# A change to a kernel

A Trainium2 kernel in raw Bass. Each change is traced through the code before it is run; then its result is given, and at the end why.

## The inputs

From the reference program:

~~~python
D_MODEL = 1024
BATCH = 1
SEQ = 512
DEPTH = 2
N_MIXERS = 3
GRID_W = 64
EPS = 1e-6
N_HEADS = 16
HEAD_DIM = D_MODEL // N_HEADS
N_KV_HEADS = 4
Q_BLOCK = 128
ROPE_THETA = 10000.0
HY_ORDER = 2
HY_EMB_DIM = 33
HY_FILTER_WIDTH = 64
HY_FAST_DECAY = 0.3
HY_SLOW_DECAY = 1.5
HY_TARGET = 1e-2
S5_GROUP = 16
S5_GROUPS = D_MODEL // S5_GROUP
S5_STATE = 64
S5_DT_MIN = 1e-3
S5_DT_MAX = 1e-1
D_FF = 2816
DEPTH_2 = 1
HEAD_DIM_2 = 64
N_HEADS_SWA = D_MODEL // (2 * HEAD_DIM_2)
N_KV_SWA = max(1, N_HEADS_SWA // 4)
N_HEADS_FOX = D_MODEL // (2 * HEAD_DIM_2)
WINDOW = 128
BLOCK = 128
D_FF_2 = ((8 * D_MODEL // 3 + 127) // 128) * 128
CONV_WIDTH = 3
NEG = -1e30
Q_A = N_HEADS_SWA * HEAD_DIM_2
KV_A = N_KV_SWA * HEAD_DIM_2
Q_B = N_HEADS_FOX * HEAD_DIM_2
F_B = N_HEADS_FOX
D_IN = Q_A + 2 * KV_A + 3 * Q_B + F_B
D_MIX = Q_A + Q_B
_drawn_inputs = setup_inputs
def setup_inputs(seed=0):
    out = dict(first_inputs(seed))
    for name, value in second_inputs(seed + 1).items():
        if name != "x":
            out[name + "_2"] = value
    return out
def setup_inputs(seed=0):
    import zlib
    import numpy as np
    out = dict(_drawn_inputs(seed))
    spreads = {}
    factors = {'norm1_g': 4.119,
     'norm2_g': 6.176,
     'final_g': 2.676,
     'attn_q_gain': 8.0,
     'attn_k_gain': 8.0,
     'hy_conv_b': 4.703,
     'hy_f_b1': 4.968,
     'hy_f_b2': 3.024,
     'hy_f_freq': 8.0,
     'ffn_conv_b': 8.0,
     'g_attn_2': 6.253,
     'sinks_2': 198.89,
     'g_mlp_2': 3.548,
     'conv_b_2': 8.0}
    for name, (base, spread) in spreads.items():
        noise = np.random.default_rng([zlib.crc32(name.encode()), seed]).standard_normal(out[name].shape)
        drawn = base * np.exp(spread * noise) if base else spread * noise
        out[name] = __import__('jax').numpy.asarray(drawn.astype(out[name].dtype))
    for name, factor in factors.items():
        out[name] = (out[name] * factor).astype(out[name].dtype)
    return out
~~~

## The kernel

This version passes the check below. Parts that the changes do not touch are left out, as marked.

~~~python
import math
import concourse.bass as bass
import numpy as np
from concourse import mybir
from concourse.alu_op_type import AluOpType as ALU
F32 = mybir.dt.float32
F32R = mybir.dt.float32r
ACT = mybir.ActivationFunctionType
AX = mybir.AxisListType
P = 128
L = 512
D = 1024
# ... lines 13 to 19 left out
HEADS = 16
# ... lines 21 to 31 left out
CH = 256
# ... lines 33 to 98 left out
def build_program(nc, A, C, out):
# ... lines 100 to 109 left out
    TRIPLE = 3 * D
    ADA0 = (TOP - 3 * TRIPLE * 4) // 32 * 32
# ... lines 112 to 122 left out
    (ident, ones, eps_col, vec, mod, gsc, silu_c, head_mean, swap_m, gain_cols, fcols, rms_cols, rstd_cols,
     mxs, nmx, sums, recs, es, bf_col, sink_b, nrm_cols, fg2, fgs) = region(
        CONST0,
        ("ident", [P, P], F32), ("ones", [P, 32], F32), ("eps_col", [P, 1], F32),
        ("vec", [P, VECTOR_ROWS], F32), ("mod", [P, 3, 6 * KT], F32), ("gsc", [P, 3, 2, KT], F32),
        ("silu_c", [P, 2, KT], F32), ("head_mean", [P, 2], F32), ("swap_m", [P, P], F32),
# ... lines 129 to 138 left out
    ada_raw = [at(f"ada_raw{i}", ADA0 + i * TRIPLE * 4, [P, TRIPLE]) for i in range(2)]
    ada_acc = at("ada_acc", ADA0 + 2 * TRIPLE * 4, [P, TRIPLE])
    bank = [nc.alloc_psum_tensor(f"bank{i}", [P, 512], F32) for i in range(8)]
# ... lines 142 to 199 left out
    def sems(prefix, names):
        return {n: sem(f"{prefix}_{n}") for n in names.split()}
    raw_in = [sem("raw_in0"), sem("raw_in1")]
    raw_done, hi_done, used = sem("raw_done"), sem("hi_done"), sem("units_used")
    ada_in = [sem("ada_in0"), sem("ada_in1")]
    ada_st, ada_mm, ada_ev = sem("ada_steps"), sem("ada_sums"), sem("ada_mods")
# ... lines 206 to 223 left out
    def split_hi(act, r, s, it, n):
# ... lines 225 to 236 left out
    def over(eng, n, body):
# ... lines 238 to 242 left out
        elif pairs == 1:
# ... lines 244 to 258 left out
    for name, units, n_el, weights in (
            [("tk", 2, UNIT, False), ("qkv", 6, UNIT, True), ("wo", 4, UNIT, True)]
            + [(f"{k}0_{h}", FH if k == "up" else KT, UNIT if k == "up" else FH * P, True) for h in (0, 1) for k in ("up", "dn")]
            + [("hyin", 12, UNIT, True), ("td", 2, UNIT, False), ("spec", ORDERS * NCH, UNIT, False), ("hyout", 4, UNIT, True)]
            + [(f"{k}1_{h}", FH if k == "up" else KT, UNIT if k == "up" else FH * P, True) for h in (0, 1) for k in ("up", "dn")]
            + [("win", 9, UNIT, True), ("wout", 4, UNIT, True)]
            + [(f"{k}2_{h}", FH if k == "up" else KT, UNIT if k == "up" else FH * P, True) for h in (0, 1) for k in ("up", "dn")]):
# ... lines 266 to 268 left out
    def cols2(w, c0, it_step, it, c1=None):
        src = w.rearrange("(k p) n -> p k n", p=P)
        def parts(slot):
            v = slot[:].rearrange("p (k n) -> p k n", k=KT)
            if c1 is None:
                return [(v[:, k:k + KT // 2, :], src[:, k:k + KT // 2, bass.ds(c0 + it_step * it, 2 * P)])
                        for k in (0, KT // 2)]
            return [(v[:, :, 0:P], src[:, :, bass.ds(c0 + it_step * it, P)]),
                    (v[:, :, P:2 * P], src[:, :, bass.ds(c1 + it_step * it, P)])]
        return parts
    def down_parts(w, half, c, it):
        src = w[half * FH * P:(half + 1) * FH * P, :].rearrange("(k p) n -> p k n", p=P)
        def parts(slot):
            v = slot[:, :FH * P].rearrange("p (k n) -> p k n", k=FH)
            return [(v[:, a:b, :], src[:, a:b, bass.ds(c * P + 2 * P * it, P)]) for a, b in ((0, 6), (6, FH))]
        return parts
    def slot_w(s):
        return (whi[s % 2][:].rearrange("p (k n) -> p k n", k=KT), wlo[s % 2][:].rearrange("p (k n) -> p k n", k=KT))
    def slot_d(s):
        return tuple(w[s % 2][:, :FH * P].rearrange("p (k n) -> p k n", k=FH) for w in (whi, wlo))
    def col(name, i):
        return vec[:, COL[name] + i:COL[name] + i + 1]
    def dcol(name, i, it, step):
        if isinstance(it, int):
            return col(name, i + step * it)
        return vec[:, bass.ds(COL[name] + i + step * it, 1)]
    def tile_of(t, i, it, step, sl=slice(None)):
        if isinstance(it, int):
            return t[:, i + step * it, sl]
        return t[:, bass.ds(i + step * it, 1), sl].rearrange("p a n -> p (a n)")
    def ada_source(T, c, it):
        w = A["ada_w"][T // 2] if T < 4 else A["w_ada_2"]
        return w[bass.ds(c * P + 2 * P * it, P), (T % 2) * TRIPLE:(T % 2 + 1) * TRIPLE]
    def ada_load_one(pool, T, c, it):
        if c >= 2:
            pool.wait_ge(ada_st, 9 * T + c + 2 * it)
        elif T:
# ... lines 306 to 311 stand in the diff
        if norm:
            norm.pool_zero(pool)
        with pool.Fori(0, KT // 2 - 1) as it:
            for c in range(2):
# ... lines 316 to 325 stand in the diff
        which = T // 4
        s = silu_c[:, which, c:c + 1] if isinstance(it, int) else silu_c[:, which, bass.ds(c + 2 * it, 1)]
        nc.vector.scalar_tensor_tensor(ada_acc[:], ada_raw[c % 2][:], s, ada_acc[:], ALU.mult, ALU.add)\
          .then_inc(ada_st, 1)
    def ada_sum(pe, T):
        pe.wait_ge(ada_st, 9 * T + 9)
        for j in range(6):
            last = nc.tensor.matmul(bank[6 + j // 3][32 * (j % 3):32 * (j % 3) + 32, :], ones[:],
                                    ada_acc[:, j * 512:(j + 1) * 512], start=True, stop=True)
        last.then_inc(ada_mm, 1)
    def ada_evict(dve, T):
        dve.wait_ge(ada_mm, T + 1)
        for b in range(2):
            nc.vector.tensor_copy(ada_row[:, b], bank[6 + b][0:96, :]).then_inc(ada_ro, 1)
    def ada_spread(queue, T):
        for b in range(2):
            queue.wait_ge(ada_ro, 2 * T + b + 1)
            for a in range(3):
                r = 12 * b + 4 * a
                queue.dma_start(ada_rows[r:r + 4, :], ada_row[32 * a:32 * a + 1, b].rearrange("p (q c) -> p q c", c=P))\
                    .then_inc(ada_sd if T else ada_sd0, 16)
    def ada_turn(pe, T):
        pe.wait_ge(ada_sd if T else ada_sd0, 16 * 6 * max(T, 1))
        nc.tensor.transpose(bank[6][:, 0:3 * KT], ada_rows[:], ident[0:3 * KT, 0:3 * KT]).then_inc(ada_tr, 1)
    def ada_mods(dve, T):
        dve.wait_ge(ada_tr, T + 1)
        b, h = T // 2, T % 2
        bias = COL["ada_b"] + T * 3 * KT if T < 4 else COL["b_ada_2"] + h * 3 * KT
        gain = (COL["norm1_g"] if h == 0 else COL["norm2_g"]) + b * KT if b < 2 else \
            COL["g_attn_2"] if h == 0 else COL["g_mlp_2"]
        m = mod[:, b, h * 3 * KT:(h + 1) * 3 * KT]
        nc.vector.tensor_tensor(m, bank[6][:, 0:3 * KT], vec[:, bias:bias + 3 * KT], ALU.add).then_inc(ada_ev, 1)
        dve.wait_ge(ada_ev, 2 * T + 1)
        nc.vector.scalar_tensor_tensor(gsc[:, b, h, :], m[:, KT:2 * KT], 1.0, vec[:, gain:gain + KT],
                                       ALU.add, ALU.mult).then_inc(ada_ev, 1)
# ... lines 361 to 375 left out
    SMALL = [(ident[:], C["identity"]), (head_mean[:], C["head_mean"]), (swap_m[:], C["swap"]),
# ... lines 377 to 407 left out
    def prep_dve(dve):
        dve.wait_ge(prep["trans"], 1)
        nc.vector.tensor_copy(vec[:, 0:4 * P], bank[4][:, 0:4 * P])
        nc.vector.tensor_copy(vec[:, 4 * P:VECTOR_ROWS], bank[5][:, 0:VECTOR_ROWS - 4 * P]).then_inc(prep["cols"], 1)
    def prep_pe(pe):
        pe.wait_ge(prep["vecs"], 16 * len(vec_pieces))
        pe.wait_ge(prep["consts"], 16 * len(SMALL))
        for t in range(PT_TILES):
            n = min(P, VECTOR_ROWS - t * P)
            last = nc.tensor.transpose(bank[4 + t // 4][:, (t % 4) * P:(t % 4) * P + n], vec_raw[0:n, t, :], ident[0:n, 0:n])
        last.then_inc(prep["trans"], 1)
    def silu_act(act):
        act.wait_ge(prep["cols"], 2)
        nc.scalar.activation(silu_c[:].rearrange("p a k -> p (a k)"), vec[:, COL["c"]:COL["c"] + 2 * KT], ACT.Silu)\
# ... lines 422 to 427 left out
    def sin_dve(dve):
        n = 0
        for i in range(2):
            dve.wait_ge(sn["pe"], i + 1)
            for step in range(6):
                if n:
                    dve.wait_ge(sn["chain"], n)
                if step == 0:
                    if i:
                        dve.wait_ge(sn["act"], i)
                    ins = nc.vector.tensor_scalar(arg[:], bank[i][0:FW, :], fcols[:, i:i + 1], fcols[:, 2:3], ALU.add, ALU.mult)
                elif step == 1:
                    ins = nc.vector.tensor_scalar(turns[:], arg[:], 1.0 / TWO_PI, ROUND, ALU.mult, ALU.add)
                elif step == 2:
                    ins = nc.vector.tensor_scalar(turns[:], turns[:], ROUND, None, ALU.subtract)
                elif step == 3:
                    ins = nc.vector.scalar_tensor_tensor(arg[:], turns[:], -TWO_PI_HI, arg[:], ALU.mult, ALU.add)
                elif step == 4:
                    ins = nc.vector.scalar_tensor_tensor(arg[:], turns[:], -TWO_PI_LO, arg[:], ALU.mult, ALU.add)
# ... lines 447 to 463 left out
    def tables_dve(dve, name, hi, lo, before, parts=(0, 1)):
# ... lines 465 to 486 left out
    def norm_row_mm(pe, g):
# ... lines 488 to 490 left out
        for b in range(4):
            ins = nc.tensor.transpose(bank[6][:, b * P:(b + 1) * P], nrm_cols[:, b:b + 1].broadcast_to([P, P]), ident[:])
        ins.then_inc(fl["nbt"], 1)
    def spectra_mm(pe, g, part, k):
# ... lines 495 to 498 left out
        for t in range(LT):
            if k == 0:
                pe.wait_ge(fl["mlo" if part else "plo"], LT * g + t + 1)
            ks = slice(k * P, (k + 1) * P)
# ... lines 503 to 505 left out
    def filter_pe(pe):
# ... lines 507 to 515 left out
        for g in range(GROUPS):
            for part in range(2):
                for k in range(LT):
# ... lines 519 to 522 left out
                    if nxt is not None and g + 1 < GROUPS:
# ... lines 524 to 527 left out
    def filter_dve(dve):
# ... lines 529 to 541 left out
        def asum_(n):
            dve.wait_ge(fl["as_"], n + 1)
            if n >= 2:
                dve.wait_ge(fl["nmm"], n - 1)
            nc.vector.tensor_tensor(asum[:, n % 2], afwd[:], abwd[:], ALU.add).then_inc(fl["fa"], 1)
        def lo(n, part):
            dve.wait_ge(fl["mhi" if part else "phi"], n + 1)
            src, h, l_ = ((sum_f, sum_h, sum_l), (dif_f, dif_h, dif_l))[part]
            nc.vector.tensor_tensor(l_[:, n % LT], src[:, n % LT], h[:, n % LT].bitcast(F32), ALU.subtract)\
              .then_inc(fl["mlo" if part else "plo"], 1)
        def rec(g):
            dve.wait_ge(fl["nmm"], LT * (g + 1))
            nc.vector.reciprocal(nrm_cols[:], bank[7][:, 0:4]).then_inc(fl["nrec"], 1)
            dve.wait_ge(fl["nrec"], 2 * g + 1)
            nc.vector.tensor_scalar(nrm_cols[:], nrm_cols[:], 1.0 / L, None, ALU.mult).then_inc(fl["nrec"], 1)
        def ev(g, part, k):
            e = 8 * g + 4 * part + k
            dve.wait_ge(fl["sp"], e + 1)
            dve.wait_ge(fl["nrow"], g + 1)
            if e >= 2:
                dve.wait_ge(fl_st[e % 2], 16 * (e // 2))
            nc.vector.tensor_tensor(spec_out[:, e % 2], bank[4 + e % 2][:], rn_row[:], ALU.mult).then_inc(fl["ev"], 1)
        dve.wait_ge(fl["in"], 32)
        for n in range(LT):
            fb(n)
            if n:
                asum_(n - 1)
        tables_dve(dve, "tk", tk_h, tk_l, 0)
        asum_(LT - 1)
        for n in range(LT):
            lo(n, 0)
# ... lines 573 to 579 stand in the diff
            for t in range(LT):
                lo(LT * g + t, 1)
            ev(g, 0, 0)
            if more:
                fb(m)
            ev(g, 0, 1)
            if more:
                fb(m + 1)
                asum_(m)
            ev(g, 0, 2)
            ada_step(dve, 0, 2 * g, 0)
            if more:
                asum_(m + 1)
            ev(g, 0, 3)
            if more:
                fb(m + 2)
            ev(g, 1, 0)
            if more:
                fb(m + 3)
                asum_(m + 2)
            ev(g, 1, 1)
            if more:
                asum_(m + 3)
                for t in range(LT):
                    lo(m + t, 0)
            ev(g, 1, 2)
            if more:
                rec(g + 1)
            ada_step(dve, 0, 2 * g + 1, 0)
# ... lines 609 to 640 left out
    def filter_pool(pool):
        for n in range(GROUPS * LT):
# ... lines 643 to 647 left out
            nc.gpsimd.tensor_tensor(sum_f[:, t], fwd[:, n % 2], bwd[:, n % 2], ALU.add)
# ... lines 649 to 656 left out
            sp.wait_ge(fl["ev"], e + 1)
            if e == 8 * (GROUPS - 1):
                xload_sp(sp)
            sp.dma_start(spectra[o, 2 * dh:2 * dh + 2, :, k, part, :].rearrange("q p c -> p q c"),
                         spec_out[:, e % 2].rearrange("p (q c) -> p q c", q=2)).then_inc(fl_st[e % 2], 16)
    def xload_sp(sp):
        sp.wait_ge(fl["fbused"], GROUPS * LT)
        sp.dma_start(x_rows[:], A["x"][0].rearrange("(t p) d -> p t d", p=P)).then_inc(xs["in"], 16)
    def xload_pe(pe):
        pe.wait_ge(xs["in"], 16)
        for k in range(KT):
            if k >= 4:
                pe.wait_ge(xs["ev"], k - 3)
            for t in range(LT):
                ins = nc.tensor.transpose(bank[k % 4][:, t * P:(t + 1) * P], x_rows[:, t, k * P:(k + 1) * P], ident[:])
            ins.then_inc(xs["pe"], 1)
    def xload_act(act, norm):
        act.wait_ge(fl["plo"], GROUPS * LT)
        act.wait_ge(fl["mlo"], GROUPS * LT)
        for k in range(KT):
            act.wait_ge(xs["pe"], k + 1)
            nc.scalar.activation(x[:, k], bank[k % 4][:], ACT.Copy).then_inc(xs["ev"], 1)
            norm.square(act, k)
            if k == 3:
                for i in range(2):
                    act.wait_ge(fl_st[i], 16 * 4 * GROUPS)
                split_hi(act, qkv_r, qkv_s, 0, UNIT)
    dn = sems("double", "g w c rt bc x")
    norm_sems = sems("norm", "sq pq ac st rt rc bc t1 hi lo")
# ... lines 686 to 691 stand in the diff
            self.late = (ring[nxt][0] + 1, ring[nxt][1] + 1, ring[nxt][2]) if nxt else None
            self.ready, self.scale, self.shift, self.mods = ready, scale, shift, mods
            self.a, self.b, self.m = KT * norm_count["norms"], norm_count["norms"], KT * norm_count["modulated"]
            self.ac0, self.pq0 = ADDS * self.b, EARLY * (self.b - 1)
            self.sq0 = EARLY + 2 * self.b
            norm_count["norms"] += 1
            norm_count["modulated"] += shift is not None
            self.done = (norm_sems["lo"], self.a)
        def square(self, act, t):
            act.wait_ge(self.ready[0], self.ready[1] + t + 1)
            if self.b == 0 and t >= 2:
                act.wait_ge(self.s["ac"], t)
            elif t == KT - 1:
                act.wait_ge(self.s["ac"], self.ac0 + ADDS)
            nc.scalar.activation(nsq[:, t % 2], x[:, t], ACT.Square).then_inc(self.s["sq"], 1)
        def act(self, act):
            for t in range(EARLY, KT):
                self.square(act, t)
            self.factors_act(act)
        def factors_act(self, act):
            s = self.s
            act.preload_act_table(ACT.Sqrt)
            act.wait_ge(s["st"], self.b + 1)
            nc.scalar.activation(rms_cols[:, 0, 0:LT], bank[7][:, 0:LT], ACT.Sqrt, bias=eps_col[:], scale=1.0 / D)\
              .then_inc(s["rt"], 1)
            self.split_and_shift(act)
        def split_and_shift(self, act):
            s = self.s
            if self.late:
                r, su, n_el = self.late
                split_hi(act, r, su, 0, n_el)
            if self.shift is not None:
                for t in range(KT):
                    act.wait_ge(s["t1"], self.m + t + 1)
                    nc.scalar.activation(hh[:, t], nt1[:, t % 2], ACT.Identity, bias=self.shift(t)).then_inc(s["hi"], 1)
        def add_squares(self, eng):
            s = self.s
            nc.vector.memset(nacc[:], 0.0).then_inc(s["ac"], 1)
            for t in range(EARLY):
                eng.wait_ge(s["sq"], t + 1)
                eng.wait_ge(s["ac"], t + 1)
                nc.vector.tensor_tensor(nacc[:], nacc[:], nsq[:, t % 2], ALU.add).then_inc(s["ac"], 1)
        def pool_zero(self, pool):
            pool.wait_ge(self.s["st"], self.b)
            nc.gpsimd.memset(nacc[:], 0.0).then_inc(self.s["ac"], 1)
        def pool_square(self, pool, c, it):
            s = self.s
            pool.wait_ge(self.ready[0], self.ready[1] + c + 1 + 2 * it)
            pool.wait_ge(s["ac"], self.ac0 + c + 1 + 2 * it)
            xt = tile_of(x, c, it, 2)
            nc.gpsimd.tensor_tensor(nsq[:, 1], xt, xt, ALU.mult).then_inc(s["pq"], 1)
            pool.wait_ge(s["pq"], self.pq0 + c + 1 + 2 * it)
            nc.gpsimd.tensor_tensor(nacc[:], nacc[:], nsq[:, 1], ALU.add).then_inc(s["ac"], 1)
        def pool(self, pool):
            pool.wait_ge(self.ready[0], self.ready[1] + 1)
            self.pool_zero(pool)
            for t in range(EARLY):
                self.pool_square(pool, t, 0)
            self.split_late(pool)
        def split_late(self, pool):
            if self.late:
                r, su, n_el = self.late
                pool.wait_ge(hi_done, su + 1)
                pool.wait_ge(raw_done, r)
                nc.gpsimd.tensor_tensor(wlo[su % 2][:, :n_el], raw[r % 2][:, :n_el], whi[su % 2][:, :n_el].bitcast(F32),
                                        ALU.subtract).then_inc(raw_done, 1)
        def pe(self, pe):
            s = self.s
# ... lines 760 to 774 stand in the diff
            nc.vector.reciprocal(rstd_cols[:, 0, 0:LT], rms_cols[:, 0, 0:LT]).then_inc(s["rc"], 1)
            if self.mods is not None:
                dve.wait_ge(ada_ev, self.mods)
            dve.wait_ge(s["bc"], self.b + 1)
            self.modulate(dve)
        def modulate(self, dve):
            s = self.s
            dve.wait_ge(self.ready[0], self.ready[1] + KT)
            for t in range(KT + 1):
                if self.shift is None:
                    if t < KT:
                        nc.vector.scalar_tensor_tensor(x[:, t], x[:, t], self.scale(t), bank[6][:], ALU.mult, ALU.mult)\
                          .then_inc(s["lo"], 1)
                    continue
                if t < KT:
                    if t >= 2:
                        dve.wait_ge(s["lo"], self.a + t - 1)
                    nc.vector.scalar_tensor_tensor(nt1[:, t % 2], x[:, t], self.scale(t), bank[6][:], ALU.mult, ALU.mult)\
                      .then_inc(s["t1"], 1)
                if t >= 1:
                    dve.wait_ge(s["hi"], self.m + t)
                    nc.vector.scalar_tensor_tensor(hl[:, t - 1], nt1[:, (t - 1) % 2], self.shift(t - 1),
                                                   hh[:, t - 1].bitcast(F32), ALU.add, ALU.subtract).then_inc(s["lo"], 1)
            if self.late:
                dve.wait_ge(raw_done, self.late[0] + 1)
    class DoubleNorm(Norm):
        def gain2(self, dve):
            g = vec[:, COL["final_g"]:COL["final_g"] + KT]
            nc.vector.tensor_tensor(fg2[:, :, 1], g, g, ALU.mult)
            nc.vector.memset(fg2[:, :, 0], 1.0).then_inc(dn["g"], 1)
# ... lines 805 to 808 left out
        def pool_square(self, pool, c, it):
# ... lines 810 to 814 left out
            nc.gpsimd.tensor_tensor(wacc[:], wacc[:], nsq[:, 1], ALU.add).then_inc(dn["w"], 1)
# ... lines 816 to 825 left out
        def pe(self, pe):
# ... lines 827 to 840 left out
            for b in range(LT):
                ins = nc.tensor.transpose(bank[6][:, b * P:(b + 1) * P], rstd_cols[:, 0, LT + b:LT + b + 1].broadcast_to([P, P]), ident[:])
            ins.then_inc(s["bc"], 1)
            for b in range(LT):
                ins = nc.tensor.transpose(bank[5][:, b * P:(b + 1) * P], rstd_cols[:, 0, b:b + 1].broadcast_to([P, P]), ident[:])
            ins.then_inc(dn["bc"], 1)
        def dve(self, dve):
# ... lines 848 to 862 left out
            link(nc.vector.tensor_tensor(fgs[:], vec[:, COL["final_g"]:COL["final_g"] + KT], gsc[:, 2, 0, :], ALU.mult))
# ... lines 864 to 880 left out
    qkv_r, qkv_s = ring["qkv"][0], ring["qkv"][1]
# ... lines 882 to 886 left out
    def project(s, h, dst):
        w = slot_w(s)
        for k in range(KT):
            ks = slice(h * P, (h + 1) * P)
            ins = three_pass(dst, (w[0][:, k, ks], w[1][:, k, ks]), (hh[:, k], hl[:, k]), k == 0, k == KT - 1)
        return ins
    def project_pair(pe, s, dsts, ready):
        w = slot_w(s)
        for k in range(KT):
            pe.wait_ge(ready[0], ready[1] + k + 1)
            for h in range(2):
                ks = slice(h * P, (h + 1) * P)
# ... lines 899 to 902 left out
    def project_rows(s, c0, n, dst, between=None):
        w = slot_w(s)
        for t in range(LT):
            for k in range(KT):
                ts = slice(t * P, (t + 1) * P)
# ... lines 908 to 930 left out
rx[:, T % 2, b * P:(b + 1) * P], ident[:])
            ins.then_inc(qk["bc"], 1)
        for i in range(6):
            pe.wait_ge(raw_done, qkv_r + i + 1)
            if i < 5:
                for h in range(2):
# ... lines 937 to 943 left out
                    elif T > 1:
# ... lines 945 to 958 left out
        for T in range(NQK):
# ... lines 960 to 983 left out
        for T in range(NQK):
# ... lines 985 to 993 left out
    def qkv_dve(dve, splits):
# ... lines 995 to 997 left out
        def rotate(T):
# ... lines 999 to 1004 left out
            nc.vector.tensor_tensor(qt[:, T % 2], qt[:, T % 2], qf[:, T % 2], ALU.add).then_inc(qk["rot"], 1)
# ... lines 1006 to 1015 left out
        for T in range(NQK):
# ... lines 1017 to 1025 left out
    class Attend:
# ... lines 1027 to 1037 left out
        def pe(self, pe, start_waits):
# ... lines 1039 to 1047 left out
            def turn(i):
# ... lines 1049 to 1052 left out
                for b in range(self.width(t) // P):
                    ins = nc.tensor.transpose(bank[3 + i % 2][:, b * P:(b + 1) * P], self.probs[:, i % 2, b * P:(b + 1) * P], ident[:])
# ... lines 1055 to 1081 left out
        def act(self, act, extra=None):
            s, steps = self.s, self.steps
            def move(i):
                h, t = steps[i]
                act.wait_ge(s["tr"], self.i0 + i + 1)
                if h >= 2:
                    act.wait_ge(s["o"], self.h0 + h - 1)
                n = self.width(t) // P
                nc.scalar.activation(self.probsT[:, h % 2, 0:n, t * P:(t + 1) * P],
                                     bank[3 + i % 2][:, 0:n * P].rearrange("p (k q) -> p k q", k=n), ACT.Copy).then_inc(s["pt"], 1)
            def heads_out(j):
                act.wait_ge(s["o"], self.h0 + 2 * j + 2)
                nc.scalar.activation(hh[:, self.tile0 + j], bank[5][:], ACT.Copy).then_inc(s["oh"], 1)
            for i, (h, t) in enumerate(steps):
                act.wait_ge(s["nm"], self.i0 + i + 1)
                if i >= 2:
                    act.wait_ge(s["tr"], self.i0 + i - 1)
                w = self.width(t)
                if self.kind == "alibi":
                    nc.scalar.activation(es[:, i % 4:i % 4 + 1], sink_b[:, h:h + 1], ACT.Exp, bias=nmx[:, i % 4:i % 4 + 1])
                    src, sc = biased[:, i % 2, 0:w], 1.0
                else:
                    src, sc = bank[i % 3][:, 0:w], SCALE
                nc.scalar.activation(self.probs[:, i % 2, 0:w], src, ACT.Exp, bias=nmx[:, i % 4:i % 4 + 1], scale=sc,
                                     accum_out=sums[:, i % 4:i % 4 + 1]).then_inc(s["ex"], 1)
                if i >= 1:
                    move(i - 1)
                if i % LT == 2 and i // LT >= 2 and i // LT % 2 == 0:
                    heads_out(i // LT // 2 - 1)
                if extra is not None:
                    extra(i)
            move(len(steps) - 1)
            heads_out(self.heads // 2 - 1)
        def dve(self, dve, extra=None):
# ... lines 1116 to 1120 left out
            def bias(i):
# ... lines 1122 to 1125 left out
                if self.kind == "causal":
                    return src, counted(nc.vector.tensor_tensor(src[:, w - P:w], src[:, w - P:w], causal[:], ALU.add))
                if self.kind == "alibi":
# ... lines 1129 to 1131 left out
                    return src, counted(nc.vector.scalar_tensor_tensor(
                        src, bank[i % 3][:, 0:w], SCALE, alibi[:, h, 2 * P - w:2 * P], ALU.mult, ALU.add))
                return src, None
            def maximum(i, src, ready):
                c = slice(i % 4, i % 4 + 1)
# ... lines 1137 to 1139 left out
            def negated(i, ready):
                h, t = steps[i]
                c = slice(i % 4, i % 4 + 1)
# ... lines 1143 to 1150 left out
            def inverse_sum(i, ready):
                c = slice(i % 4, i % 4 + 1)
# ... lines 1153 to 1155 left out
            def normalise(i, ready):
                h, t = steps[i]
                w, c = self.width(t), slice(i % 4, i % 4 + 1)
# ... lines 1159 to 1163 left out
            for i in range(len(steps)):
                c = slice(i % 4, i % 4 + 1)
# ... lines 1166 to 1171 left out
                if self.kind == "alibi":
                    total = counted(nc.vector.tensor_tensor(sums[:, c], sums[:, c], es[:, c], ALU.add))
# ... lines 1174 to 1184 left out
                if extra is not None:
                    extra(i)
            heads_out(self.heads // 2 - 1)
    G = HEADS // KV_HEADS
    attn1 = Attend("attn", HEADS, lambda h, t: qh[:, h, t * P:(t + 1) * P], lambda h, t: kh[:, h // G, :],
# ... lines 1190 to 1198 left out
    class Back:
# ... lines 1200 to 1207 left out
        def pe(self, pe):
            for i in range(4):
                pe.wait_ge(raw_done, self.r0 + i + 1)
                w = slot_w(self.s0 + i)
                for h in range(2):
                    if i >= 2:
                        pe.wait_ge(self.s["x"], self.x0 + 2 * i + h - 3)
                    for k in range(KT):
# ... lines 1216 to 1218 left out
                        ks = slice(h * P, (h + 1) * P)
# ... lines 1220 to 1222 left out
        def dve(self, dve, split):
            for i in range(4):
                for h in range(2):
# ... lines 1226 to 1230 left out
                    nc.vector.scalar_tensor_tensor(x[:, m], bank[m % 4][:], gate(self.b, 0, m, 0, 0), x[:, m],
                                                   ALU.mult, ALU.add).then_inc(self.s["x"], 1)
        def act(self, act, split):
            for i in range(4):
                split(i)
    class Ffn:
        def __init__(self, b, w_up, w_down, norm, conv_w, conv_b, gate_off, both, nxt, T):
# ... lines 1238 to 1241 left out
            self.up = [ring[f"up{b}_{h}"] for h in (0, 1)]
            self.dn = [ring[f"dn{b}_{h}"] for h in (0, 1)]
# ... lines 1244 to 1253 left out
        def pe(self, pe):
            s = self.s
            for half in (0, 1):
# ... lines 1257 to 1274 left out
                else:
                    up(0, 0)
                    if self.T is not None:
# ... lines 1278 to 1280 left out
                    if self.T is not None:
# ... lines 1282 to 1298 left out
        def act(self, act):
            s = self.s
            for half in (0, 1):
                r0, s0, n_el, n = self.up[half]
                def up(c, it, half=half, s0=s0):
                    U = FH * half + c
                    p = U % 2
                    act.wait_ge(s["t0"], U + 1 + 2 * it)
                    g = self.cols(half, c, it, "g")
                    mid = g[2] if self.both else g[1]
                    nc.scalar.activation(fc[:, p], bank[2 * p][:], ACT.Identity, bias=g[3], scale=mid).then_inc(s["a1"], 1)
                    act.wait_ge(used, s0 + c + 1 + 2 * it)
                    if self.both:
                        v = self.cols(half, c, it, "v")
                        nc.scalar.activation(fv[:, p], bank[2 * p + 1][:], ACT.Identity, bias=v[3], scale=v[2]).then_inc(s["a1"], 1)
                    act.wait_ge(s["cg"], U + 1 + 2 * it)
                    nc.scalar.activation(fs[:, p], fc[:, p], ACT.Silu).then_inc(s["sl"], 1)
                    act.wait_ge(s["hd"], U + 1 + 2 * it)
                    nc.scalar.activation(tile_of(hid_h, c, it, 2), fh[:, p], ACT.Copy).then_inc(s["hi"], 1)
                act.preload_act_table(ACT.Silu)
                split_ahead(act, split_hi, n, r0, s0, n_el, self.dn[half][0:3], up)
                nxt = self.up[1][0:3] if half == 0 else self.nxt
                r0, s0, n_el, n = self.dn[half]
                split_ahead(act, split_hi, n, r0, s0, n_el, nxt, lambda c, it: None, 2 - half)
# ... lines 1323 to 1328 left out
        def dve(self, dve):
            s = self.s
            for half in (0, 1):
                r0, s0, n_el, n = self.up[half]
                def up(c, it, half=half):
# ... lines 1334 to 1336 left out
                    if not self.both:
                        dve.wait_ge(s["a1"], U + 1 + 2 * it)
                        nc.vector.scalar_tensor_tensor(fc[:, p, 1:L], bank[2 * p][:, 0:L - 1], g[0], fc[:, p, 1:L],
                                                       ALU.mult, ALU.add).then_inc(s["cv"], 1)
                        dve.wait_ge(s["cv"], U + 1 + 2 * it)
                        nc.vector.scalar_tensor_tensor(fc[:, p, 0:L - 1], bank[2 * p][:, 1:L], g[2], fc[:, p, 0:L - 1],
                                                       ALU.mult, ALU.add).then_inc(s["cg"], 1)
                        val = bank[2 * p + 1][:]
                    else:
                        v = self.cols(half, c, it, "v")
                        dve.wait_ge(s["a1"], 2 * U + 1 + 4 * it)
                        nc.vector.scalar_tensor_tensor(fc[:, p, 1:L], bank[2 * p][:, 0:L - 1], g[1], fc[:, p, 1:L],
                                                       ALU.mult, ALU.add).then_inc(s["cv"], 1)
                        dve.wait_ge(s["cv"], 3 * U + 1 + 6 * it)
                        nc.vector.scalar_tensor_tensor(fc[:, p, 2:L], bank[2 * p][:, 0:L - 2], g[0], fc[:, p, 2:L],
                                                       ALU.mult, ALU.add).then_inc(s["cg"], 1)
                        dve.wait_ge(s["a1"], 2 * U + 2 + 4 * it)
                        nc.vector.scalar_tensor_tensor(fv[:, p, 1:L], bank[2 * p + 1][:, 0:L - 1], v[1], fv[:, p, 1:L],
                                                       ALU.mult, ALU.add).then_inc(s["cv"], 1)
                        dve.wait_ge(s["cv"], 3 * U + 2 + 6 * it)
                        nc.vector.scalar_tensor_tensor(fv[:, p, 2:L], bank[2 * p + 1][:, 0:L - 2], v[0], fv[:, p, 2:L],
                                                       ALU.mult, ALU.add).then_inc(s["cv"], 1)
                        dve.wait_ge(s["cv"], 3 * U + 3 + 6 * it)
                        val = fv[:, p]
                    dve.wait_ge(s["sl"], U + 1 + 2 * it)
                    nc.vector.tensor_tensor(fh[:, p], fs[:, p], val, ALU.mult).then_inc(s["hd"], 1)
                    dve.wait_ge(s["hi"], U + 1 + 2 * it)
                    nc.vector.tensor_tensor(tile_of(hid_l, c, it, 2), fh[:, p], tile_of(hid_h, c, it, 2).bitcast(F32),
                                            ALU.subtract).then_inc(s["hl"], 1)
                if self.T is not None and half:
                    ada_evict(dve, self.T)
                split_ahead(dve, split_lo, n, r0, s0, n_el, self.dn[half][0:3], up)
                nxt = self.up[1][0:3] if half == 0 else self.nxt
                r0, s0, n_el, n = self.dn[half]
# ... lines 1371 to 1377 stand in the diff
                    xt = tile_of(x, c, it, 2)
                    nc.vector.scalar_tensor_tensor(xt, bank[4 + V % 2][:], gate(self.b, 1, c, it, 2), xt,
                                                   ALU.mult, ALU.add).then_inc(s["xd"], 1)
                    if self.T is not None and not (half and c == KT - 1):
                        ada_step(dve, self.T + half, c, it)
                split_ahead(dve, split_lo, n, r0, s0, n_el, nxt, down, 2 - half)
    hs = sems("hyena", "t0 m d1 d2 zh zl f px yf yh yl iv ze zu zh2 zl2 tr")
    in_r, in_s, in_n, IN_UNITS = ring["hyin"]
    spec_r = ring["spec"][0]
    out_r, out_s, out_n, _ = ring["hyout"]
    CHUNKS = ORDERS * NCH
    def hyena_sp(sp):
        over(sp, IN_UNITS, lambda c, it: load(sp, in_r + c, it, cols2(A["hy_w_in"][0], 2 * P * c, 4 * P, it)))
        for part in range(2):
            load(sp, ring["td"][0] + part, 0, table_parts("dft_signal", part))
        for i in range(2):
            sp.wait_ge(fl_st[i], 16 * 4 * GROUPS)
        for g in range(CHUNKS):
            src = spectra[g // NCH, g % NCH].rearrange("p k s c -> p (k s c)")
            load(sp, spec_r + g, 0, lambda slot: [(slot[:, a:a + UNIT // 2], src[:, a:a + UNIT // 2]) for a in (0, UNIT // 2)])
    def hyena_in_pe(pe, norm):
        def unit(c, it, gated=False):
            pe.wait_ge(raw_done, in_r + c + 1 + 2 * it)
            if c >= 2:
                pe.wait_ge(hs["d2"], 2 * (c - 1) + 4 * it)
            banks = (bank[2 * (c % 2)][:], bank[2 * (c % 2) + 1][:])
            if gated:
                first, second = project_pair(pe, in_s + c, banks, norm.done)
                first.then_inc(hs["t0"], 1)
# ... lines 1407 to 1415 left out
    def u_tile(c, it, h, sl=slice(None)):
        return tile_of(u, 2 * c + h, it, 4, sl)
    def hyena_in_act(act):
# ... lines 1419 to 1427 left out
        def split_and_unit(c, it):
            split_hi(act, in_r + c + 2, in_s + c + 2, it, in_n)
# ... lines 1430 to 1435 left out
    def hyena_in_dve(dve):
        def unit(c, it):
            for h in range(2):
                dve.wait_ge(hs["m"], 2 * c + h + 1 + 4 * it)
                t1 = u_tile(c, it, h, slice(1, L))
                nc.vector.scalar_tensor_tensor(t1, bank[2 * (c % 2) + h][:, 0:L - 1], dcol("hy_conv_w", 2 * c + h, it, 4), t1,
                                               ALU.mult, ALU.add).then_inc(hs["d1"], 1)
            for h in range(2):
                dve.wait_ge(hs["d1"], 2 * c + h + 1 + 4 * it)
                t0 = u_tile(c, it, h, slice(0, L - 1))
                nc.vector.scalar_tensor_tensor(t0, bank[2 * (c % 2) + h][:, 1:L], dcol("hy_conv_w", 6 * KT + 2 * c + h, it, 4), t0,
                                               ALU.mult, ALU.add).then_inc(hs["d2"], 1)
# ... lines 1448 to 1455 left out
    def turn_pe(pe, n):
# ... lines 1457 to 1463 left out
        for t in range(LT):
            ins = nc.tensor.transpose(bank[6 + n % 2][:, t * P:(t + 1) * P], u[:, n % KT, t * P:(t + 1) * P], ident[:])
# ... lines 1466 to 1478 left out
    def forward_pe(pe, g):
        q = g % NCH
        pe.wait_ge(hs["zl"], KT * (g // NCH) + 2 * q + 2)
        for k in range(LT):
            if g:
                pe.wait_ge(hs["px"], LT * (g - 1) + k + 1)
            for part in range(2):
                for t in range(LT):
                    ks, cs = slice(k * P, (k + 1) * P), slice(q * CH, (q + 1) * CH)
                    ins = three_pass(bank[k][:, part * CH:(part + 1) * CH], (td_h[:, part, t, ks], td_l[:, part, t, ks]),
                                     (zt_h[:, t, cs], zt_l[:, t, cs]), t == 0, t == LT - 1)
            ins.then_inc(hs["f"], 1)
    def inverse_pe(pe, g):
        for c in range(2):
            if g:
                pe.wait_ge(hs["ze"], 2 * (g - 1) + c + 1)
            for k in range(LT):
                if c == 0:
                    pe.wait_ge(hs["yl"], LT * g + k + 1)
                for part in range(2):
                    cs = slice(c * P, (c + 1) * P)
                    ins = three_pass(bank[4 + c][:], (y_h[:, k, part, cs], y_l[:, k, part, cs]),
# ... lines 1501 to 1514 left out
    def hyena_dve(dve):
# ... lines 1516 to 1520 left out
        def product(g):
# ... lines 1522 to 1524 left out
            for k in range(LT):
# ... lines 1526 to 1540 left out
                nc.vector.tensor_tensor(y_f[:, 1], pt1[:, 1], pt2[:, 0], ALU.add).then_inc(hs["yf"], 1)
        def result(g):
            o, q = divmod(g, NCH)
            for c in range(2):
# ... lines 1545 to 1547 left out
                nc.vector.scalar_tensor_tensor(z, z, col("hy_skip", o * KT + ct), bank[4 + c][:], ALU.mult, ALU.add)\
# ... lines 1549 to 1567 left out
    def hyena_act(act):
# ... lines 1569 to 1578 left out
        for g in range(CHUNKS):
            if g + 1 < CHUNKS:
                high(g + 1)
            else:
                for k in range(2):
                    split_hi(act, out_r + k, out_s + k, 0, out_n)
# ... lines 1585 to 1618 left out
    for T in range(14):
# ... lines 1620 to 1622 left out
        elif i == 2:
            if h == 0:
                HEAD_TILES[T] = (ka[:, 0], ka[:, 1])
        elif i < 5:
# ... lines 1627 to 1632 left out
        return sum(T in HEAD_TILES for T in range(tiles))
    def hybrid_pe(pe, norm):
        for i in range(9):
            pe.wait_ge(raw_done, win_r + i + 1)
            s = win_s + i
            for h in range(2):
# ... lines 1639 to 1649 left out
                if i >= 7:
                    w = slot_w(s)
                    for t in (2 * h, 2 * h + 1):
                        for k in range(KT):
                            ts = slice(t * P, (t + 1) * P)
                            ins = three_pass(bank[T % 4][:, (t % 2) * 256:(t % 2) * 256 + 256], (hh[:, k, ts], hl[:, k, ts]),
                                             (w[0][:, k], w[1][:, k]), k == 0, k == KT - 1)
                elif T == 5:
# ... lines 1658 to 1665 left out
            if i == 2:
                pe.wait_ge(ada_ev, 2 * 5 + 1)
                pe.wait_ge(hy["wfh"], 2)
                for t in range(LT):
                    for k in range(KT):
                        ts = slice(t * P, (t + 1) * P)
# ... lines 1672 to 1674 left out
            if i == 3:
                pe.wait_ge(hy["fc"], 1)
                for t in range(LT):
                    ins = nc.tensor.transpose(bank[7][0:FOX_HEADS, t * P:(t + 1) * P], f_rows[:, t * FOX_HEADS:(t + 1) * FOX_HEADS], ident[:])
# ... lines 1679 to 1684 left out
    def hybrid_act(act, splits):
        act.wait_ge(hy["wf"], 16)
        nc.scalar.activation(wf_h[:], wf[:], ACT.Copy).then_inc(hy["wfh"], 1)
        for T in range(18):
# ... lines 1689 to 1693 left out
            elif T == 5:
# ... lines 1695 to 1705 left out
    def hybrid_dve(dve, splits):
# ... lines 1707 to 1713 left out
        for T in range(18):
# ... lines 1715 to 1724 left out
            if T == 9:
                dve.wait_ge(hy["ft"], 2)
                link(nc.vector.tensor_scalar(f_x[:], bank[7][0:FOX_HEADS, :], bf_col[:], None, ALU.add))
                link(nc.vector.scalar_tensor_tensor(f_n[:], f_x[:], -1.0, f_x[:], ALU.mult, ALU.min))
            if T == 12:
# ... lines 1730 to 1734 left out
                link(nc.vector.tensor_tensor_scan(f_n[:], f_one[:], f_x[:], 0.0, ALU.mult, ALU.add))
# ... lines 1736 to 1739 left out
    def out_pe(pe, norm):
        pe.wait_ge(norm.done[0], norm.done[1] + KT)
        for i in range(2 * LT):
# ... lines 1743 to 1745 left out
            for k in range(4):
                ins = nc.tensor.transpose(bank[i % 4][:, k * P:(k + 1) * P], x[:, 4 * half + k, t * P:(t + 1) * P], ident[:])
# ... lines 1748 to 1758 left out
    back1 = Back("wo", A["attn_w_o"][0], 0, (hh, hl), lambda k: [(attn1.s["ol"], attn1.j0 + k + 1)])
# ... lines 1760 to 1762 left out
    n1 = mod_norm((xs["ev"], 0), 0, 0, "qkv")
# ... lines 1764 to 1772 left out
    def ahead(split, eng, key, nxt):
        r0, s0, n_el, n = ring[key]
        def go(i):
            if i + 2 < n:
                split(eng, r0 + i + 2, s0 + i + 2, 0, n_el)
            elif nxt and not (i + 1 == n and nxt.startswith("up")):
                r, s, m, _ = ring[nxt]
                split(eng, r + i + 2 - n, s + i + 2 - n, 0, m)
        return go
    with nc.Block() as block:
        @block.sync
        def _(sp):
# ... lines 1785 to 1802 left out
        def _(pool):
# ... lines 1804 to 1812 left out
            ada_load_first(pool, 2)
            ada_load_rest(pool, 2)
            ada_spread(pool, 2)
            ada_load_first(pool, 3)
            ada_load_rest(pool, 3, n3)
            n3.split_late(pool)
            ada_spread(pool, 3)
            n4.pool(pool)
            pool.wait_ge(used, out_s + 4)
            ada_load_first(pool, 4)
            ada_load_rest(pool, 4)
            ada_spread(pool, 4)
            ada_load_first(pool, 5)
            pool.wait_ge(ffn1.s["hl"], 2 * FH)
            pool.wait_ge(dn["g"], 1)
            nc.gpsimd.memset(wacc[:], 0.0).then_inc(dn["w"], 1)
            n6.pool_zero(pool)
            for c in range(EARLY):
                ada_load_one(pool, 5, 2 + c, 0)
                n6.pool_square(pool, c, 0)
            n6.split_late(pool)
            ada_spread(pool, 5)
            hybrid_pool(pool)
            n7.pool(pool)
            n8.pool(pool)
        @block.scalar
        def _(act):
            prep_act(act)
            sin_act(act)
            filter_act(act)
# ... lines 1843 to 1849 stand in the diff
            n3.act(act)
            hyena_in_act(act)
            hyena_act(act)
            back2.act(act, ahead(split_hi, act, "hyout", "up1_0"))
            n4.act(act)
            ffn1.act(act)
            n6.act(act)
            hybrid_act(act, ahead(split_hi, act, "win", "wout"))
            swa.act(act)
            fox.act(act)
            back3.act(act, ahead(split_hi, act, "wout", "up2_0"))
            n7.act(act)
            ffn2.act(act)
            n8.act(act)
            out_act(act)
        @block.vector
        def _(dve):
            ones_dve(dve)
            sin_dve(dve)
            filter_dve(dve)
            ada_evict(dve, 0)
            n1.add_squares(dve)
            split_lo(dve, qkv_r, qkv_s, 0, UNIT)
            ada_mods(dve, 0)
# ... lines 1874 to 1885 stand in the diff
            ada_mods(dve, 1)
            n2.dve(dve)
            ffn0.dve(dve)
            n3.dve(dve)
            ada_step(dve, 3, KT - 1, 0)
            ada_evict(dve, 3)
            hyena_in_dve(dve)
            hyena_dve(dve)
            back2.dve(dve, ahead(split_lo, dve, "hyout", "up1_0"))
            n4.dve(dve)
            n6.gain2(dve)
            ffn1.dve(dve)
            n6.dve(dve)
            n6.residual(dve)
            ada_step(dve, 5, KT - 1, 0)
            ada_evict(dve, 5)
            hybrid_dve(dve, ahead(split_lo, dve, "win", "wout"))
            swa.dve(dve)
            fox.dve(dve)
            dve.wait_ge(dn["x"], KT)
            back3.dve(dve, ahead(split_lo, dve, "wout", "up2_0"))
            n7.dve(dve)
            ffn2.dve(dve)
            n8.dve(dve)
        @block.tensor
        def _(pe):
            sin_pe(pe)
            filter_pe(pe)
            ada_sum(pe, 0)
# ... lines 1915 to 1918 left out
            attn1.pe(pe, [(qk["done"], NQK), (qk["vd"], 1)])
# ... lines 1920 to 1962 left out
~~~

## The check

Each version is built for the chip and then run in the instruction-level simulator with its race detector on. The run must end, and the outputs must be finite and agree with the reference within bounds. A version can fail by a data race, a semaphore race, a deadlock, NaN or inf, wrong values, a read of memory that it has not written, or a refusal by the build. The simulator fills memory that was never written with NaN and refuses most reads of bytes that still belong to an earlier tile. The race detector takes semaphore waits and drains, with what follows from them, as order. Queue order serves between TensorE's matmuls and transposes, except in the row-tile case below; on another engine it does not order a compute instruction's write after an earlier compute instruction's read, whatever the distance. It also counts as data races, when nothing orders them, two engines on one PSUM bank and 32-partition quadrant, reads included; two matmuls from different row tiles of one tiling mode into one bank and quadrant; and two Pool instructions in which different Q7 cores both read or both write the same 16 partitions, the cores being counted from each operand's start partition. A wait on an engine's compute instruction covers its earlier compute instructions. Most reads of SBUF or PSUM bytes last written under another tensor's name are refused, padding included.

## Change 1, to the kernel above

~~~diff
--- before.py
+++ after.py
@@ -306,6 +306,7 @@
             pool.wait_ge(ada_st, 9 * T - 1 + c)
         pool.dma_start(ada_raw[c % 2][:], ada_source(T, c, it)).then_inc(ada_in[c % 2], 16)
     def ada_load_first(pool, T):
+        ada_zero(pool, T)
         ada_load_one(pool, T, 0, 0)
         ada_load_one(pool, T, 1, 0)
     def ada_load_rest(pool, T, norm=None):
@@ -316,10 +317,19 @@
                 ada_load_one(pool, T, 2 + c, it)
                 if norm:
                     norm.pool_square(pool, c, it)
-    def ada_zero(dve, T):
+    def ada_zero(pool, T):
         if T:
-            dve.wait_ge(ada_mm, T)
-        nc.vector.memset(ada_acc[:], 0.0).then_inc(ada_st, 1)
+            pool.wait_ge(ada_mm, T)
+        nc.gpsimd.memset(ada_acc[:], 0.0).then_inc(ada_st, 1)
+    ADA_PIECES = 4
+    def ada_piece(dve, T, c, piece):
+        dve.wait_ge(ada_in[c % 2], 16 * (4 * T + c // 2 + 1))
+        dve.wait_ge(ada_st, 9 * T + 1 + c)
+        cs = slice(piece * TRIPLE // ADA_PIECES, (piece + 1) * TRIPLE // ADA_PIECES)
+        ins = nc.vector.scalar_tensor_tensor(ada_acc[:, cs], ada_raw[c % 2][:, cs], silu_c[:, T // 4, c:c + 1],
+                                             ada_acc[:, cs], ALU.mult, ALU.add)
+        if piece == ADA_PIECES - 1:
+            ins.then_inc(ada_st, 1)
     def ada_step(dve, T, c, it):
         dve.wait_ge(ada_in[c % 2], 16 * (4 * T + c // 2 + 1) + 16 * it)
         dve.wait_ge(ada_st, 9 * T + 1 + c + 2 * it)
@@ -573,7 +583,6 @@
         rec(0)
         prep_dve(dve)
         dve.wait_ge(prep["silu"], 1)
-        ada_zero(dve, 0)
         for g in range(GROUPS):
             m = LT * (g + 1)
             more = g + 1 < GROUPS
@@ -686,6 +695,9 @@
     EARLY = KT - 2
     ADDS = EARLY + 1
     norm_count = {"norms": 0, "modulated": 0}
+    def keep_warm(n):
+        for _ in range(n):
+            nc.tensor.matmul(bank[4][:], ident[:], vec[:, 0:512], start=True, stop=True)
     class Norm:
         def __init__(self, ready, scale, shift, mods, nxt=None):
             self.s = norm_sems
@@ -760,15 +772,20 @@
             pe.wait_ge(s["ac"], self.ac0 + ADDS)
             for t, src in enumerate((nacc, nsq[:, 0], nsq[:, 1])):
                 if t:
+                    if t == 2:
+                        keep_warm(1)
                     pe.wait_ge(s["sq"], self.sq0 + t)
                 for b in range(LT):
                     ins = nc.tensor.matmul(bank[7][:, b:b + 1], src[:, b * P:(b + 1) * P], ones[:, 0:1],
                                            start=(t == 0 and b == 0), stop=(t == 2), skip_group_check=True)
             ins.then_inc(s["st"], 1)
+            keep_warm(1)
             pe.wait_ge(s["rc"], self.b + 1)
             for b in range(LT):
                 ins = nc.tensor.transpose(bank[6][:, b * P:(b + 1) * P], rstd_cols[:, 0, b:b + 1].broadcast_to([P, P]), ident[:])
             ins.then_inc(s["bc"], 1)
+            if self.shift is not None:
+                keep_warm(2)
         def dve(self, dve):
             s = self.s
             dve.wait_ge(s["rt"], self.b + 1)
@@ -1371,7 +1388,6 @@
                 if self.T is not None:
                     if half:
                         ada_mods(dve, self.T)
-                    ada_zero(dve, self.T + half)
                 def down(c, it, half=half, s0=s0):
                     V = KT * half + c
                     dve.wait_ge(used, s0 + c + 1 + 2 * it)
@@ -1843,7 +1859,7 @@
             xload_act(act, n1)
             n1.factors_act(act)
             qkv_act(act, ahead(split_hi, act, "qkv", "wo"))
-            attn1.act(act, lambda i: ahead(split_hi, act, "qkv", "wo")(5) if i == 2 else None)
+            attn1.act(act, lambda i: ahead(split_hi, act, "qkv", "wo")(5) if i == 8 else None)
             back1.act(act, ahead(split_hi, act, "wo", "up0_0"))
             n2.act(act)
             ffn0.act(act)
@@ -1874,12 +1890,10 @@
             n1.dve(dve)
             qkv_dve(dve, ahead(split_lo, dve, "qkv", "wo"))
             def beside_attention(i):
-                if i == 2:
+                if i == 9:
                     ahead(split_lo, dve, "qkv", "wo")(5)
-                elif i == 4:
-                    ada_zero(dve, 1)
-                elif i % 8 == 7:
-                    ada_step(dve, 1, i // 8, 0)
+                if 4 <= i % 8:
+                    ada_piece(dve, 1, i // 8, i % 8 - 4)
             attn1.dve(dve, beside_attention)
             ada_evict(dve, 1)
             back1.dve(dve, ahead(split_lo, dve, "wo", "up0_0"))
~~~

### Trace

**Step 1. The diff by hunk.**
- `ada_load_first` now calls `ada_zero(pool, T)` before its two loads.
- `ada_zero` moves to Pool: `nc.gpsimd.memset(ada_acc[:], 0.0)`, increments `ada_st`, waits `ada_mm` for T > 0. New `ada_piece` does quarter-width updates of `ada_acc`.
- `filter_dve` loses `ada_zero(dve, 0)`.
- New `keep_warm(n)`: matmul of `ident` and `vec[:, 0:512]` into `bank[4]`.
- `Norm.pe` calls it before the third source, after `st`, and twice after `bc` where a shift exists.
- `Ffn.dve` loses `ada_zero(dve, self.T + half)`.
- `attn1.act` moves its extra split from i = 2 to i = 8.
- `beside_attention` moves its split to i = 9, drops the zero at i = 4, and replaces the step at i % 8 == 7 with pieces at i % 8 = 4..7.

**Step 2. Does the `ada_st` count still add up?** Per T there is one zero and eight steps, so 9. The zero of T brings 9T to 9T+1. Step c waits `9 * T + 1 + c` and leaves 9T+2+c; c = 7 leaves 9T+9, which `ada_sum` awaits. `ada_load_one` with c = 2, it = 0 waits 9T+2, the value after step 0, which frees slot 0. At it = 2, c = 3 it waits 9T+7, after step 5, and loads chunk 7 into slot 1. The sums match those before the change.

**Step 3. Can the two producers of `ada_st` overlap?** The zero of T waits `ada_mm` ≥ T. That increment sits on the last matmul of `ada_sum(T-1)`, itself behind `ada_st` ≥ 9T. So all nine earlier increments precede the memset, and the next step waits for 9T+1. No wait can be met by a different mix of increments. The same chain orders the memset after the PE reads of `ada_acc` and after the DVE writes. For T = 0 no printed reader or writer of `ada_acc` comes before the memset.

**Step 4. Can the new Pool wait close a cycle?** Pool now stops at `ada_mm` ≥ T inside `ada_load_first`. In the printed order, `ada_spread(pool, 2)` precedes first(3), spread(3) precedes first(4), spread(4) precedes first(5). Each spread waits `ada_ro`, made by `ada_evict`, which waits `ada_mm` ≥ T+1. So the new wait is already met at those three places. The places of first(0), first(1) and first(2) are left out. First(1) needs `ada_sum(0)`, behind DVE's step 7 of T = 0. That in turn needs all T = 0 loads, which must precede first(1) on Pool, since slot 0 is reused. First(2) needs `ada_sum(1)`, which needs T = 1's loads, again earlier on Pool. Nothing printed shows Pool owing DVE or PE something after those points.

**Step 5. Could the earlier zero hit bytes in use under another name?** The wait `pool.wait_ge(used, out_s + 4)` before first(4) suggests that the region is shared with the Hyena phase. The zero of T = 4 stands after that wait, which means that the output projection has consumed everything the Hyena chain made. T = 2, 3 and 5 follow a T that used the buffer. For T = 0, the layout of the preparation buffers is left out, so an overlap of `ada_acc` with them is not shown either way.

**Step 6. Is the Pool memset legal?** `ada_acc` is SBUF, 128 partitions from 0, so each Q7 core keeps its own 16 partitions. No PSUM is touched.

**Step 7. The pieces.** attn1 has 16 heads by 4 tiles, 64 steps. i = 4 gives c = 0, piece 0, columns 0:768; i = 7 gives 2304:3072 with the increment; i = 36 gives c = 4, piece 0; i = 63 gives c = 7, piece 3. All 32 appear once. Do same-engine accesses without an increment leave a hole? Pieces of one c are disjoint. The next c waits `9 * T + 1 + c`, met only by the previous piece 3, and a wait on it covers the earlier pieces. Pool's reload of `ada_raw` waits the same count. The scalar `silu_c[:, T // 4, c:c + 1]` is [P, 1] with T // 4 = 0, as in `ada_step`. The `ada_in` threshold for T = 1, c = 0 is 16·5, the fifth load on that slot. Correct.

**Step 8. The moved splits.** `go(5)` with n = 6 splits unit 1 of "wo". ACT does this at the end of its step 8; before it, `move(7)` needs the transpose of step 7, hence DVE's work through step 7. DVE blocks on that high half at the end of its step 9, after giving what ACT's step 8 needs. PE needs neither unit until `back1`, after attention. DVE's next ordered split comes in `back1`, so the unit order holds. No cycle results.

**Step 9. `keep_warm` operands.** `ident` is [128, 128], `vec[:, 0:512]` is fp32, and the output is 512 fp32 columns, one 2 KiB bank. `prep_dve` writes `vec[:, 0:4 * P]` under that name before any `ada_step` of T = 0, and `ada_sum(0)` waits for the last of those steps before `n1.pe`. The read is covered.

**Step 10. Who else uses `bank[4]` at n1?** DVE's `ev` reads `bank[4 + e % 2]`. The last even e is 30, `ev(3, 1, 2)`, printed before `ada_step(dve, 0, 7, 0)`. `ada_sum(0)` waits `ada_st` ≥ 9, which that step supplies. e = 31 is on bank 5. Ordered.

**Step 11. After an FFN (n3, n8).** `down` reads `bank[4 + V % 2]`; the last on bank 4 is V = 14, tile 6. Is the first warm matmul early enough to meet it? It comes at t == 2, after the t = 1 wait for `sq0 + 1`, the square of tile 6. `square` waits `ready[1] + t + 1` for that tile, DVE's increment for V = 14. For b = 0, sq0 = 6 and the seventh square is again tile 6. Tile 7's eviction, which may still run, reads bank 5. The placement one line earlier than the `sq0 + 2` wait is therefore still behind the right eviction.

**Step 12. After the projections (n2, n4, n7).** `Back` evicts from banks 0 to 3. In attention, ACT reads `bank[3 + i % 2]`; i = 63 uses bank 4 in `move(63)`, before ACT's last `heads_out`. back1's operand wait on `attn1.s["ol"]` follows that. The Hyena `result` reads `bank[4 + c]` on DVE, and back2's operands derive from those results; its printed part omits the exact wait. `DoubleNorm` has its own `pe`, so n6 makes no warm call.

**Step 13. Do the later warm matmuls harm a successor?** All follow the first in PE order, and no other engine is given bank 4 until a later PE instruction signals. Bank 7's open group and bank 6's transposes lie in other banks. The warm matmul takes all 128 rows. It sets `start=True`, and the Trainium skill's PSUM page confines that clearing to its own bank, so `bank[7]` sums survive.

**Step 14. Weighing.** No fault was found. The riskiest new access is the first `keep_warm` write to `bank[4]` in n3 and n8, closed by `pe.wait_ge(s["sq"], self.sq0 + t)` at t = 1. The remaining doubt is the hidden Pool order around first(0) to first(2) and the hidden layout at T = 0. The forecast is that the version passes.

Verdict before the run: it passes the check (chance of passing: 80 in 100).

### Result

The version passed the check.

## Why change 1 passed

A near version failed with a data race:

~~~text
RaceCondition: Single-core race (core 0)
WRITE(x_res_72) without proper synchronization with prior op READ(x_res_72) which is PE instruction #9640, but this WRITE is only synchronized with PE instructions through #9638.
Prior Instruction I-16421 :  PE Matmult out=[dt.float32@bank4_set:[[512, 128], [1, 512]]] in=[dt.float32@x_res_72_set:[[4096, 128], [1, 512]], dt.float32@ident_49_set:[[128, 128], [1, 128]]] start_tensor_calc=True stop_tensor_calc=True tile_size=(128, 128) tile_position=(0, 0) 
[cut]
~~~

From that version to this one:

~~~diff
--- before.py
+++ after.py
@@ -698,5 +698,5 @@
     def keep_warm(n):
         for _ in range(n):
-            nc.tensor.matmul(bank[4][:], ident[:], x[:, 0], start=True, stop=True)
+            nc.tensor.matmul(bank[4][:], ident[:], vec[:, 0:512], start=True, stop=True)
     class Norm:
         def __init__(self, ready, scale, shift, mods, nxt=None):
@@ -785,5 +785,6 @@
                 ins = nc.tensor.transpose(bank[6][:, b * P:(b + 1) * P], rstd_cols[:, 0, b:b + 1].broadcast_to([P, P]), ident[:])
             ins.then_inc(s["bc"], 1)
-            keep_warm(2)
+            if self.shift is not None:
+                keep_warm(2)
         def dve(self, dve):
             s = self.s
~~~

The easiest place to break was the source of the warm matmul, read with no increment of its own. In the near version `keep_warm` read `x[:, 0]`, and `keep_warm(2)` stood after `ins.then_inc(s["bc"], 1)` for every norm that uses `Norm.pe`. A norm with `self.shift is None` writes `x[:, t]` in place in `modulate`, with `bc` as its latest wait on PE. That count covers PE up to the last transpose, not the two matmuls behind it.

The message fits: the read goes from `x_res_72` into `bank4`, it is PE instruction #9640, and the write is ordered only through #9638, two earlier. The writer is cut from the message; likely it is that in-place scaling, in n8.

Two lines now keep it right. `vec[:, 0:512]` is last written, in the printed code, by `prep_dve`, long before. `if self.shift is not None:` drops the two late matmuls where x is scaled in place; the earlier two precede the `bc` increment, so a wait on it covers them. Either line alone would likely remove this pair (not run).

The rule is the check's: waits and drains make order, and a wait on a compute instruction covers that engine's earlier compute instructions, not its later ones.

On a chip. No chip run of this version is shown, and a pass in the simulator leaves that open.

The trace in hindsight. The forecast was right. Steps 9 to 13 carried it: operands written first, `bank[4]` free at each norm. Step 9 asked only who writes `vec` before the read; no step asked who overwrites a warm operand afterwards, which is the near version's fault. Here it closes, since the printed code writes `vec` only in `prep_dve`.

One sentence is false: step 4 counts first(2) among the left-out places, but `ada_load_first(pool, 2)` is printed; only the lines before it are left out. The conclusion does not change. Recounted: e = 30 as the last even one, V = 14 on bank 4, and 32 pieces over 64 steps all hold.

Step 4 rested on the left-out places of first(0) and first(1) and the left-out lines before first(2), step 5 on left-out layout, and step 12 on left-out waits; step 12 also never traced n7 after fox. The pass settles these doubts for the check only.

To carry over. When filler matmuls are added behind the instruction that carries a semaphore increment, check who later overwrites their source: a wait on that increment does not cover them, so the source must stay unwritten or a later signal must order the write.
